# A change to a kernel

A Trainium2 kernel in raw Bass. Each change is traced through the code before it is run; then its result is given, and at the end why.

## The inputs

From the reference program:

~~~python
D_MODEL = 1024
BATCH = 1
SEQ = 2048
DEPTH = 1
CHUNK = 64
N_MIXERS = 3
PLE_DIM = 256
D_FF = 4 * D_MODEL
NORM_EPS = 1e-6
SSM_GROUP = 16
SSM_GROUPS = D_MODEL // SSM_GROUP
SSM_STATE = 64
DT_MIN = 1e-3
DT_MAX = 1e-1
CONV_WIDTH = 3
FOX_HEAD_DIM = 64
FOX_HEADS = D_MODEL // FOX_HEAD_DIM
Q_BLOCK = 128
N_SSM_LAYERS = len(range(0, DEPTH, N_MIXERS))
N_CONV_LAYERS = len(range(1, DEPTH, N_MIXERS))
N_FOX_LAYERS = len(range(2, DEPTH, N_MIXERS))
D_MIX = D_MODEL
EPS = 1e-6
NEG = -1e30
ATT_HEAD_DIM = 64
D_ATT = D_MIX // 4
ATT_HEADS = D_ATT // ATT_HEAD_DIM
ATT_LEFT_CHUNKS = 8
ATT_BAND = (ATT_LEFT_CHUNKS + 1) * CHUNK
MAX_REL = 128
N_REL = 2 * MAX_REL + 1
D_ML = D_MIX // 2
ML_HEADS = 4
ML_HEAD_DIM = D_ML // ML_HEADS
ML_CONV = 4
D_CONV = D_MIX - D_ATT - D_ML
CONV_WIDTH_2 = 31
IN_SIZES = (D_ATT, D_ATT, D_ATT, D_ATT,
            D_ML, D_ML, D_ML, D_ML, D_ML,
            ML_HEADS, ML_HEADS,
            D_CONV, D_CONV, D_CONV)
def setup_inputs(seed=0):
    out = dict(first_inputs(seed))
    for name, value in second_inputs(seed + 1).items():
        if name != "x":
            out[name + "_2"] = value
    return out
def setup_inputs(seed=0):
    import zlib
    import numpy as np
    out = dict(_drawn_inputs(seed))
    spreads = {}
    factors = {'norm_ple': 2.747, 'ssm_lam_re': 8.0, 'ml_b_i_2': 5.173}
    for name, (base, spread) in spreads.items():
        noise = np.random.default_rng([zlib.crc32(name.encode()), seed]).standard_normal(out[name].shape)
        drawn = base * np.exp(spread * noise) if base else spread * noise
        out[name] = __import__('jax').numpy.asarray(drawn.astype(out[name].dtype))
    for name, factor in factors.items():
        out[name] = (out[name] * factor).astype(out[name].dtype)
    return out
~~~

## The kernel

This version passes the check below. Parts that the changes do not touch are left out, as marked.

~~~python
from contextlib import ExitStack
import concourse.bass as bass
from concourse import mybir
ALU = mybir.AluOpType
ACT = mybir.ActivationFunctionType
AX = mybir.AxisListType
F32 = mybir.dt.float32
F32R = mybir.dt.float32r
P = 128
SEQ = 2048
D = 1024
EPS = 1e-6
# ... lines 13 to 518 left out
NB = 2
TB = SEQ // NB
KD = D // P
F_GROUPS, F_TILES = 8, 4
# ... lines 523 to 531 left out
JOB_PLE = JOB_STAT2 + 1
JOB_STAT3 = JOB_PLE + 2 * KD
JOB_FM = JOB_STAT3 + 2
JOB_GI = JOB_FM + N_FM
# ... lines 536 to 539 left out
N_COPY = N_JOB - JOB_FM
# ... lines 541 to 545 left out
before = lambda j, by_act: sum(b == by_act for b in BY_ACT[:j])
# ... lines 547 to 556 left out
def dense(nc, env, d, ctx):
# ... lines 558 to 560 left out
    X = sb("X", [P, KD, TB])
    x_at = nc.sbuf_base - KD * TB * 4
    Tt = sb("Tt", [P, KD, TB])
    t_at = nc.sbuf_base - KD * TB * 4
    AH, AL = sb("AH", [P, KD, TB], F32R), sb("AL", [P, KD, TB], F32R)
    FH, FL = sb("FH", [P, F_TILES, TB], F32R), sb("FL", [P, F_TILES, TB], F32R)
    SQ0 = nc.alloc_sbuf_tensor_at("SQ0", [P, 2, TB], F32, offset=nc.sbuf_base - 2 * F_TILES * TB * 4)
    WR = [sb(f"WR{i}", [P, TB]) for i in range(2)]
    WH = [sb(f"WH{i}", [P, TB], F32R) for i in range(2)]
    WL = [sb(f"WL{i}", [P, TB], F32R) for i in range(2)]
    SG = [sb(f"SG{i}", [P, 2, TB // 2]) for i in range(2)]
    V = [sb(f"V{i}", [P, 2, TB // 2]) for i in range(2)]
    RB = sb("RB", [P, TB])
    ones = sb("ones_d", [P, P])
    cv_n, cu_n = 2 * TB * 4, -(-2 * (C_TAPS - 1 + TB) * 4 // 32) * 32
    CV = nc.alloc_sbuf_tensor_at("CV", [P, 2, TB], F32, offset=x_at)
    CU = nc.alloc_sbuf_tensor_at("CU", [P, 2, C_TAPS - 1 + TB], F32, offset=x_at + cv_n)
    MX = nc.alloc_sbuf_tensor_at("MX", [P, 2, M_TAPS - 1 + TB], F32, offset=x_at + cv_n + cu_n)
# ... lines 579 to 587 left out
    GH = [FH[:].rearrange("p a b -> p (a b)").rearrange("p (k n) -> p k n", k=KD), None]
# ... lines 589 to 591 left out
    ps4 = [ps(f"ps_job{i}", [P, 2, TB // 2]) for i in range(4)]
    raw_loaded = [sem("raw_loaded0"), sem("raw_loaded1")]
    hi_done, raw_free = sem("w_hi_done"), sem("w_raw_free")
    job_done, sg_done, mix_done, xadd = sem("job_done"), sem("sg_done"), sem("mix_done"), sem("x_added")
# ... lines 596 to 600 left out
    gsc_done, rr_done, ms_done = sem("gsc_done"), sem("rr_done"), sem("ms_done")
# ... lines 602 to 604 left out
    with nc.Block() as block:
        @block.sync
        def _(sp):
# ... lines 608 to 618 left out
            with sp.Fori(0, NB) as tb:
                tok = sp.snap(tb * TB, min_val=0, max_val=SEQ - TB)
                for n in range(2):
                    for a, name in ((AH, "y_hi"), (AL, "y_lo")):
                        src = d[name][:, :, bass.ds(sp.snap(tok + n * (TB // 2), min_val=0, max_val=SEQ - TB // 2), TB // 2)]
                        sp.dma_start(a[:, :, n * (TB // 2):(n + 1) * (TB // 2)].bitcast(F32),
# ... lines 625 to 627 left out
                sp.dma_start(X[:], d["x_feat"][:, :, bass.ds(tok, TB)].rearrange("k p n -> p k n")).then_inc(ld_x, 16)
# ... lines 629 to 632 left out
                sp.dma_start(Tt[:, 0:2], d["p_feat"][:, :, bass.ds(tok, TB)].rearrange("k p n -> p k n")).then_inc(ld_p, 16)
# ... lines 634 to 649 left out
        def _(act):
# ... lines 651 to 664 left out
            with act.Fori(0, NB) as tb:
                job0, w0 = tb * N_JOB, tb * (N_TILE // 2)
                def gates(b):
                    for j in range(4):
                        act.wait_ge(job_done, job0 + (1 + j) + 4 * b)
                        if j % 2 == 0:
                            act.wait_ge(mix_done, 16 * tb + 2 * b + (j // 2 + 1))
                            act.activation(SG[j // 2][:], ps4[j][:], ACT.Sigmoid).then_inc(sg_done, 1)
                        whi(w0 + 2 * b + (j // 2 + 1), j % 2)
                def ple_gate(m):
                    act.wait_ge(job_done, job0 + (JOB_PLE + 2 * m + 1))
                    whi(w0 + (TILE_PLE + 4 + m) // 2, m % 2)
                    act.wait_ge(gsc_done, 8 * tb + (m + 3))
                    act.activation(SG[m % 2][:], SG[m % 2][:], ACT.Sigmoid).then_inc(sg_done, 1)
                def squares(n, k, count, gain=None):
                    act.wait_ge(xadd, N_XADD * tb + (2 + count))
# ... lines 681 to 684 left out
                def inverse_rms(job, n, out):
                    act.wait_ge(job_done, job0 + (job + 1))
                    act.activation(SG[0][:], ps4[job % 4][:], ACT.Ln, bias=eps[:]).then_inc(ln_done, 1)
# ... lines 688 to 695 left out
                def last_norms():
                    inverse_rms(JOB_STAT3, 3, SG[1][:])
# ... lines 698 to 718 left out
                def group(fg, last):
                    w1 = w0 + fg * F_TILES + TILE_MLP // 2
                    for f in range(F_TILES):
# ... lines 722 to 725 left out
                        act.activation(halves(FH[:, f]), SG[f % 2][:], ACT.Square).then_inc(fh_done, 1)
# ... lines 727 to 737 left out
                for i in range(2):
                    hi(w0 + (TILE_PLE + 2) // 2, i, FH[:, 2 + i])
# ... lines 740 to 742 left out
                for k in range(2):
                    act.copy(FH[:, k], Tt[:, k]).then_inc(ph_done, 1)
# ... lines 745 to 754 left out
                act.dma_start(d["x2"][:, :, bass.ds(tb * TB, TB)].rearrange("k p n -> p k n"), X[:]).then_inc(st_x, 16)
                tok = bass.ds(tb * TB, TB)
# ... lines 757 to 761 left out
                def take(j):
                    src, fn = ps4[(JOB_FM + j) % 4][:], ACT.Sigmoid if KINDS[j] in ("c_b", "tm_sigmoid") else ACT.Silu
                    if BY_ACT[j]:
                        act.wait_ge(job_done, job0 + (JOB_FM + j + 1))
# ... lines 766 to 772 left out
                def store(j):
# ... lines 774 to 785 left out
                    elif KINDS[j] == "gi":
                        n = j - GI_AT
                        dst, src = d["gi"][:, bass.ds(tb * TB + n * (TB // 2), TB // 2)], v[0:8, 0]
                    else:
                        g = [i for i in range(4) if TM_AT + sum(TM_JOBS[:i]) <= j][-1]
                        n = j - TM_AT - sum(TM_JOBS[:g])
                        per = TB // TM_JOBS[g]
                        dst = d["tm"][bass.ds(tb * TB + n * per, per), sum(TM_COLS[:g]):sum(TM_COLS[:g + 1])]
# ... lines 794 to 796 left out
                for j in range(N_COPY):
                    if j < N_FM:
                        act.wait_ge(job_done, job0 + (JOB_FM + j + 1))
# ... lines 800 to 803 left out
                    for g in range(3):
                        if j == TM_AT + sum(TM_JOBS[:g]):
                            act.wait_ge(job_done, job0 + (JOB_FM + j))
# ... lines 807 to 821 left out
        def _(pool):
# ... lines 823 to 834 left out
            with pool.Fori(0, NB) as tb:
# ... lines 836 to 844 left out
                with pool.Fori(0, F_GROUPS) as fg:
                    w1 = w0 + fg * (2 * F_TILES) + TILE_MLP
                    for f in range(F_TILES):
# ... lines 848 to 850 left out
                        pool.tensor_tensor(halves(FL[:, f]), V[f % 2][:], halves(FH[:, f]).bitcast(F32), ALU.subtract).then_inc(fl_done, 1)
# ... lines 852 to 854 left out
                for i in range(2):
                    lo(w0 + (TILE_PLE + 2 + i), i, FL[:, 2 + i], FH[:, 2 + i], WR[i][:])
                for k in range(2):
                    pool.wait_ge(ph_done, 2 * tb + k + 1)
                    pool.tensor_tensor(FL[:, k], Tt[:, k], FH[:, k].bitcast(F32), ALU.subtract).then_inc(pl_done, 1)
# ... lines 860 to 874 left out
        def _(dve):
            dve.memset(V[0][:, 0, 0:1], 0.0).then_inc(mix_done, 2)
            dve.memset(V[0][:, 0, 1:2], 0.0).then_inc(xadd, 2)
            dve.sem_inc(gsc_done, 2)
# ... lines 879 to 889 left out
            with dve.Fori(0, NB) as tb:
                job0 = tb * N_JOB
                def mix(job, base, m, s):
# ... lines 893 to 897 left out
                    dve.tensor_tensor(V[s][:], ps4[(job + 2 * s + 1) % 4][:], SG[s][:], ALU.mult).then_inc(mix_done, 1)
# ... lines 899 to 901 left out
                def scale_gate(m):
# ... lines 903 to 905 left out
                    dve.tensor_tensor(SG[m % 2][:], ps4[(JOB_PLE + 2 * m) % 4][:], halves(RB[:]), ALU.mult).then_inc(gsc_done, 1)
# ... lines 907 to 914 left out
                def gained(i, count, k):
                    dve.wait_ge(xadd, N_XADD * tb + (2 + count + k + 1))
# ... lines 917 to 920 left out
                def last_norms():
# ... lines 922 to 925 left out
                    dve.wait_ge(job_done, job0 + (JOB_STAT3 + 2))
                    dve.tensor_tensor(V[0][:], ps4[(JOB_STAT3 + 1) % 4][:], V[0][:], ALU.mult).then_inc(ms_done, 1)
# ... lines 928 to 950 left out
                def group(fg, last):
                    for f in range(F_TILES):
# ... lines 953 to 957 left out
                        dve.scalar_tensor_tensor(SG[f % 2][:], ps4[(JOB_MLP + f) % 4][:], 0.0, halves(RB[:]),
# ... lines 959 to 964 left out
                    for m in range(KD):
                        dve.wait_ge(job_done, job0 + fg * (F_TILES + KD) + (JOB_MLP + F_TILES + m + 1))
                        xm = halves(X[:, m])
                        dve.tensor_tensor(xm, xm, ps4[(JOB_MLP + F_TILES + m) % 4][:], ALU.add).then_inc(xadd, 1)
# ... lines 969 to 983 left out
                def convolve(j, i):
                    x, out, m0 = MX[:, i % 2], V[j % 2], MC_INC * 8 * tb + MC_INC * i + 1
                    tail = slice(TB, TB + M_TAPS - 1)
                    dve.wait_ge(mc, m0)
                    dve.wait_ge(conv_out, 8 * tb + (i + 1))
                    dve.tensor_copy(halves(x[:, M_TAPS - 1:]), ps4[(JOB_FM + j) % 4][:]).then_inc(copied, 1)
# ... lines 990 to 992 left out
                    for k in range(M_TAPS):
                        xk = halves(x[:, k:k + TB])
# ... lines 995 to 1001 left out
                def add_tap(n):
                    k, t = n // 2, n % 2
                    xk = CU[:, t, k:k + TB]
# ... lines 1005 to 1016 left out
                for j in range(N_COPY):
                    if not BY_ACT[j]:
                        dve.wait_ge(job_done, job0 + (JOB_FM + j + 1))
                    src = ps4[(JOB_FM + j) % 4]
# ... lines 1021 to 1038 left out
                dve.tensor_copy(cu_tail[:], CU[:, :, TB:]).then_inc(cu_free, 1)
        @block.tensor
        def _(pe):
# ... lines 1042 to 1048 left out
            halves_of = [slice(n * (TB // 2), (n + 1) * (TB // 2)) for n in range(2)]
            def two_by_parts(jobs, k_tiles, ah, al, wait, between=None):
                for ks in (range(k_tiles - 1), (k_tiles - 1,)):
                    for q, (slot, wh, wl) in enumerate(jobs):
                        for n, t in enumerate(halves_of):
                            for k in ks:
                                if n == 0 and q == 0:
                                    wait(k)
                                for i, (l, r) in enumerate(((wh(k), ah[:, k, t]), (wh(k), al[:, k, t]), (wl(k), ah[:, k, t]))):
                                    last = pe.matmul(ps4[slot][:, n], l, r, start=(k == 0 and i == 0),
# ... lines 1059 to 1063 left out
            def two_by_passes(jobs, k_tiles, ah, al, wait_hi, wait_lo, between=None):
                for k in range(k_tiles):
                    wait_hi(k)
                    for slot, wh, wl in jobs:
                        for n, t in enumerate(halves_of):
                            pe.matmul(ps4[slot][:, n], wh(k), ah[:, k, t], start=(k == 0), stop=False)
                            pe.matmul(ps4[slot][:, n], wl(k), ah[:, k, t], start=False, stop=False)
                if between:
                    between()
                for k in range(k_tiles):
                    wait_lo(k)
                    for slot, wh, wl in jobs:
                        for n, t in enumerate(halves_of):
                            last = pe.matmul(ps4[slot][:, n], wh(k), al[:, k, t], start=False, stop=(k == k_tiles - 1))
                        if k == k_tiles - 1:
                            last.then_inc(job_done, 1)
            def job(slot, k_tiles, wh, wl, ah, al, wait=None, wait_half=None):
                for n in range(2):
                    if wait_half:
                        wait_half(n)
                    t = slice(n * (TB // 2), (n + 1) * (TB // 2))
                    last = product(ps4[slot][:, n], k_tiles,
                                   lambda k: ((wh(k), ah[:, k, t]), (wh(k), al[:, k, t]), (wl(k), ah[:, k, t])),
                                   wait if n == 0 else None)
                last.then_inc(job_done, 1)
            def tile(s, at=0):
                return (lambda k: WH[s][:, (at + k) * P:(at + k + 1) * P]), (lambda k: WL[s][:, (at + k) * P:(at + k + 1) * P])
            def stat(slot, count, acc=RB[:]):
                pe.wait_ge(acc_done, count)
                for n in range(2):
                    last = pe.matmul(ps4[slot][:, n], ones[:], acc[:, n * (TB // 2):(n + 1) * (TB // 2)], start=True, stop=True)
                last.then_inc(job_done, 1)
            pe.wait_ge(ones_set, 1)
            with pe.Fori(0, NB) as tb:
                w0 = tb * N_TILE
                with pe.Fori(0, N_GLU // 4) as b:
                    pe.wait_ge(copied, N_BY_DVE * tb + 4)
                    pe.wait_ge(gated, N_BY_ACT * tb + 1)
                    for j in range(4):
                        pe.wait_ge(raw_free, w0 + 4 * b + (j + 3))
                        pe.wait_ge(mix_done if j % 2 else sg_done, 16 * tb + 2 * b + (j // 2 + 1))
                        job(j, KD, *tile(j % 2), AH, AL,
                            wait_half=(lambda n: pe.wait_ge(ld_y[n], 32 * tb + 32)) if j == 0 else None)
                def group(fg, first):
                    w1 = w0 + fg * (2 * F_TILES) + TILE_MLP
                    x1 = N_XADD * tb + KD * fg
                    if first:
                        pe.wait_ge(raw_free, w1 + 4)
                        pe.wait_ge(mix_done, 16 * tb + (KD - 1 + 2))
                        pe.wait_ge(sg_done, 16 * tb + (KD + 2))
                        two_by_passes([((JOB_MLP + f) % 4, *tile(f % 2)) for f in range(2)], KD, AH, AL,
                                      lambda k: pe.wait_ge(ah_done, 24 * tb + (k + 1)),
                                      lambda k: pe.wait_ge(al_done, 24 * tb + (k + 1)),
                                      lambda: stat(JOB_STAT1 % 4, 32 * tb + 8))
                    for f in range(2 if first else 0, F_TILES):
                        pe.wait_ge(raw_free, w1 + (f + 3))
                        pe.wait_ge(xadd, x1 + (f + 5 + 2))
                        if (JOB_MLP + f) % 4 == JOB_STAT1 % 4:
                            pe.wait_ge(r_done, 4 * tb + 1)
                        job((JOB_MLP + f) % 4, KD, *tile(f % 2), AH, AL)
                    pe.wait_ge(raw_free, w1 + (F_TILES + 3))
                    pe.wait_ge(relu_done, 32 * tb + 4 * fg + 2)
                    two_by_parts([((JOB_MLP + F_TILES + m) % 4, *tile(0, m * F_TILES)) for m in range(2)], F_TILES, FH, FL,
                                 lambda k: pe.wait_ge(fl_done, 32 * tb + 4 * fg + (k + 1 + 2)))
                    for m in range(2, KD):
                        if m % 2 == 0:
                            pe.wait_ge(raw_free, w1 + (F_TILES + m // 2 + 3))
                        if m < 4:
                            pe.wait_ge(relu_done, 32 * tb + 4 * fg + (m + 1))
                        else:
                            pe.wait_ge(xadd, x1 + (KD + m - 3 + 2))
                        job((JOB_MLP + F_TILES + m) % 4, F_TILES, *tile(m // 2 % 2, m % 2 * F_TILES), FH, FL)
                group(0, True)
                with pe.Fori(1, F_GROUPS) as fg:
                    group(fg, False)
                pe.wait_ge(raw_free, w0 + (TILE_PLE + 4))
                pe.wait_ge(xadd, N_XADD * tb + (2 + KD + KD * F_GROUPS))
                gate01 = [((JOB_PLE + 2 * m) % 4, *tile(m)) for m in range(2)]
                def gate_part(m, ks):
                    slot, wh, wl = gate01[m]
                    for n, t in enumerate(halves_of):
                        for k in ks:
                            if m == 0 and n == 0:
                                pe.wait_ge(al_done, 24 * tb + (8 + k + 1))
                            for i, (l, r) in enumerate(((wh(k), AH[:, k, t]), (wh(k), AL[:, k, t]), (wl(k), AH[:, k, t]))):
                                last = pe.matmul(ps4[slot][:, n], l, r, start=(k == 0 and i == 0), stop=(k == KD - 1 and i == 2))
                    return last
                for m in range(2):
                    gate_part(m, range(KD - 1))
                stat(JOB_STAT2 % 4, 32 * tb + 16)
                for m in range(KD):
                    if m < 2:
                        gate_part(m, (KD - 1,)).then_inc(job_done, 1)
                    else:
                        pe.wait_ge(raw_free, w0 + (TILE_PLE + m + 5))
                        pe.wait_ge(gsc_done, 8 * tb + (m + 1))
                        job((JOB_PLE + 2 * m) % 4, KD, *tile(m % 2), AH, AL)
                    if m == 0:
                        pe.wait_ge(raw_free, w0 + (TILE_PLE + 6))
                        pe.wait_ge(pl_done, 2 * tb + 2)
                    if m == 1:
# ... lines 1165 to 1172 stand in the diff
                        done = before(j - 4, by_act) + 1
                        if by_act:
                            pe.wait_ge(gated, N_BY_ACT * tb + (done + 1))
                        else:
                            pe.wait_ge(copied, N_BY_DVE * tb + (done + 4))
                pe.wait_ge(raw_free, w0 + (TILE_FM + 4))
                two_by_passes([((JOB_FM + j) % 4, *tile(j % 2)) for j in range(2)], KD, AH, AL,
                              lambda k: pe.wait_ge(ah_done, 24 * tb + (16 + k + 1)),
                              lambda k: pe.wait_ge(al_done, 24 * tb + (16 + k + 1)))
                for j in range(2, N_FM):
                    pe.wait_ge(raw_free, w0 + (TILE_FM + j + 3))
                    slot_read(j)
                    job((JOB_FM + j) % 4, KD, *tile(j % 2), AH, AL)
                pe.wait_ge(gl_done, 1)
                for n in range(2):
                    t = slice(n * (TB // 2), (n + 1) * (TB // 2))
                    slot_read(GI_AT + n)
                    product(ps4[(JOB_GI + n) % 4][0:8, 0], KD,
                            lambda k: ((gwh[:, k], AH[:, k, t]), (gwh[:, k], AL[:, k, t]), (gwl[:, k], AH[:, k, t]))
                            ).then_inc(job_done, 1)
                c, tiles = TM_AT, 0
                for g in range(4):
                    n = TM_COLS[g]
                    tiles += n // P
                    pe.wait_ge(raw_free, w0 + (TILE_TM + tiles + 2))
                    per = TB // P // TM_JOBS[g]
                    for j in range(TM_JOBS[g]):
                        slot_read(c)
                        out = ps4[(JOB_FM + c) % 4][:].rearrange("p a b -> p (a b)")
                        for i in range(per):
                            t = slice((j * per + i) * P, (j * per + i + 1) * P)
                            last = product(out[:, i * n:(i + 1) * n], KD,
                                           lambda k: ((AH[:, k, t], GH[g % 2][:, k, 0:n]), (AL[:, k, t], GH[g % 2][:, k, 0:n]),
                                                      (AH[:, k, t], GL[g % 2][:, k, 0:n])))
                        last.then_inc(job_done, 1)
                        c += 1
A_HEADS, A_DIM = 4, 64
A_TILES = A_HEADS * A_DIM // P
QB = 128
N_QB = SEQ // QB
WIN = 512 + QB
KT = WIN // QB
NEG = -1e30
NQ4 = 4
ROWS_AT, ROWS_STEP = 4, 2
QC = SEQ // NQ4
def attention(nc, env, d, ctx):
    sb, ps, sem = tools(nc, ctx)
    ident, eps = env["ident"], env["eps"]
    qk = sb("at_qk", [P, 2 * A_TILES, SEQ])
    z = sb("at_z", [P, A_TILES, SEQ])
    v = sb("at_v", [P, N_QB, A_HEADS * A_DIM])
    bias = sb("at_bias", [P, A_HEADS, WIN])
    gain = sb("at_gain", [P, 2])
    blk = sb("at_blk", [P, P])
    half = sb("at_half", [P, 2])
    sq = sb("at_sq", [P, 2, QC])
    lnv, rr = sb("at_ln", [P, 2, QC]), sb("at_r", [P, 2, QC])
    qs = sb("at_qs", [P, 2, 2, A_TILES, QB])
    sbv = sb("at_sb", [P, 2, WIN])
    e = sb("at_e", [P, 2, WIN])
    pT = sb("at_pT", [P, 2, KT, QB])
    mx, ng, sm, rc = (sb(f"at_{n}", [P, 2]) for n in ("mx", "ng", "sm", "rc"))
    o = sb("at_o", [P, 2, A_HEADS * A_DIM])
    om = sb("at_om", [P, 2, A_TILES, QB])
    s_ps = [ps(f"at_s_ps{i}", [P, 2, 512]) for i in range(2)]
    t_ps = ps("at_t_ps", [P, 2 * 512])
    o_ps = [ps(f"at_o_ps{i}", [P, 512]) for i in range(2)]
    x_ps = o_ps[1][:, 256:512].rearrange("p (t n) -> p t n", n=QB)
    ld_z, ld_v, ld_b, ld_g = (sem(f"at_ld_{n}") for n in ("z", "v", "b", "g"))
    ld_qk = [sem(f"at_ld_qk{k}") for k in range(2 * A_TILES)]
    blk_set, bias_set, g_done = sem("at_blk_set"), sem("at_bias_set"), sem("at_g_done")
    sq_done, ms_done, ln_done, r_done, qk_done = (sem(f"at_{n}_done") for n in ("sq", "ms", "ln", "r", "qk"))
    qs_done, s_done, b_done, n_done, e_done, t_done, p_done, pv_done, rc_done, o_done, x_done, m_done = (
        sem(f"at_{n}_done") for n in ("qs", "s", "b", "neg", "e", "t", "p", "pv", "rc", "o", "x", "m"))
    may_add, ld_cv = sem("at_may_add"), sem("at_ld_cv")
    st = [sem("at_st0"), sem("at_st1")]
    N_NORM = 2 * A_TILES * NQ4
    rows = env["rows"]
    def schedule(engine, stages, extra=None):
# ... lines 1253 to 1566 left out
    S = {n: sem(f"m_{n}_done") for n in names}
# ... lines 1568 to 2104 left out
~~~

## The check

Each version is built for the chip and then run in the instruction-level simulator with its race detector on. The run must end, and the outputs must be finite and agree with the reference within bounds. A version can fail by a data race, a semaphore race, a deadlock, NaN or inf, wrong values, a read of memory that it has not written, or a refusal by the build. The simulator fills memory that was never written with NaN and refuses most reads of bytes that still belong to an earlier tile. The race detector takes semaphore waits and drains, with what follows from them, as order. Queue order serves between TensorE's matmuls and transposes, except in the row-tile case below; on another engine it does not order a compute instruction's write after an earlier compute instruction's read, whatever the distance. It also counts as data races, when nothing orders them, two engines on one PSUM bank and 32-partition quadrant, reads included; two matmuls from different row tiles of one tiling mode into one bank and quadrant; and two Pool instructions in which different Q7 cores both read or both write the same 16 partitions, the cores being counted from each operand's start partition. A wait on an engine's compute instruction covers its earlier compute instructions. Most reads of SBUF or PSUM bytes last written under another tensor's name are refused, padding included.

## Change 1, to the kernel above

~~~diff
--- before.py
+++ after.py
@@ -1165,8 +1165,13 @@
                         pe.wait_ge(r_done, 4 * tb + 2)
                     pe.wait_ge(mix_done, 16 * tb + (KD + m + 1))
                     job((JOB_PLE + 2 * m + 1) % 4, 2, ple(FH, m), ple(FL, m), FH, FL)
+                def turn_over(slot, count):
+                    for i in range(count):
+                        pe.matmul(ps4[slot][:, i % 2], FH[:, 2, 0:P], FH[:, i % 2, 0:TB // 2], start=True, stop=True)
+                turn_over(JOB_STAT3 % 4, 32)
                 stat(JOB_STAT3 % 4, 32 * tb + 31, RB1)
                 stat((JOB_STAT3 + 1) % 4, 32 * tb + 32, RB2)
+                turn_over(JOB_FM % 4, 36)
                 def slot_read(j):
                     if j >= 4:
                         by_act = BY_ACT[j - 4]
~~~

### Trace

1. The diff has one hunk, on the PE queue, between the last PLE product and `slot_read`.
 - It defines `turn_over(slot, count)`. Each trip is a closed matmul (`start=True, stop=True`) into `ps4[slot][:, i % 2]`, with `FH[:, 2, 0:P]` stationary and `FH[:, i % 2, 0:TB // 2]` moving.
 - It calls `turn_over(JOB_STAT3 % 4, 32)` before the two stats and `turn_over(JOB_FM % 4, 36)` after them. There is no new wait or increment, and no new tensor.

2. Slots. There are 16 GLU jobs, since the mix counts give 8 pairs per block. STAT1 is issued by `between`, ahead of the first MLP jobs' `job_done` increments, so it is 16 and `JOB_MLP` is 17. The test `(JOB_MLP + f) % 4 == JOB_STAT1 % 4` then fires at f = 3. Eight groups of 12 jobs end at 112. STAT2 is 113, PLE starts at 114, STAT3 is 130 and FM is 132. The first call writes slot 2 and the second writes slot 0. The stats use slots 2 and 3.

3. Operand legality. `FH` is F32R in SBUF on both sides. K is 128, the stationary has 128 columns, and the moving operand has 512 columns. The output `[:, n]` is 512 fp32, which is 2 KiB, one bank. Trips i = 0, 1, 16 and 31 alternate banks 0 and 1 of the slot. All of this is legal.

4. Do the junk values survive? `stat` writes both halves of slot 2 with `start=True`. In slot 0, FM job 0 begins with `start=(k == 0)` on each half. The Trainium skill's PSUM page says a first matmul clears the bits and overwrites, so no sum inherits junk. No open group lives in slot 0 or 2: gate 6 (job 126, slot 2) and gate 7 (job 128, slot 0) have both stopped.

5. Is `FH` written at this point? `act.copy(FH[:, k], Tt[:, k])` fills 0 and 1. `hi(..., FH[:, 2 + i])` fills 2 and 3. PE waited `pl_done` at `2 * tb + 2` and used these bytes in the eight products. The reads are finite and under the same name for the first call.

6. Slot 2 before the first call: who still reads it? Gate 6's product is read by `scale_gate(6)` on DVE. PE's last waits are `gsc_done >= 8*tb + 8`, which with the initial 2 means gates 0 to 5, and `mix_done >= 16*tb + 16`, which with the initial 2 means 14 of this block, so PLE mixes 0 to 5. The old stat sat behind `acc_done` 31, but the new matmuls come before that wait. Could DVE still be reading slot 2?
 It depends on whether `scale_gate(6)` precedes mix 5 on the DVE queue. If so, the wait on mix 5 covers it. The calls are left out. `SG[m % 2]` is double-buffered, and PE's gate m asks only for scale m-2, so running scale m+1 ahead of mix m fits the counts. That would close the race, but the printed lines do not prove it.

7. Slot 0 before the second call. Its reader is `scale_gate(7)`. PE has passed `acc_done` at `32*tb + 31` and `32*tb + 32`, the sums over X after all eight PLE additions. Addition 7 needs mix 7, which needs the sigmoid of scaled gate 7. The read is finished.

8. Who overwrites `FH` during the calls? `SQ0` is allocated at `nc.sbuf_base - 2 * F_TILES * TB * 4`, 32 KiB back, exactly the start of `FH`, so it covers `FH[:, 0:2]`. If the last norm's squares went there, the second call would read another name's bytes. The body of `squares` is left out. Squares that follow the additions of x during PLE would meet PE still reading `FH[:, 0:2]` up to job 129, so they fit a different buffer, and the name `SQ0` fits the first norm.

9. `GH[0]` also aliases `FH`. Its weight tiles come after the FM tiles in the raw ring, whose conversions follow FM `job_done` values. The skill's TensorE page says matmuls complete in program order, so an FM increment covers both calls. Next block's `FH` writes come later still.

10. Semaphores: nothing was added, every job count is unchanged, and the stats increment once each. There is no new wait to block on.

11. Weighing: no certain fault is visible. The riskiest access is the first write to slot 2 against `scale_gate(6)`, closed by `pe.wait_ge(mix_done, 16 * tb + (KD + m + 1))` if the scale runs one ahead. Next is `SQ0` over `FH`. The forecast is a pass, with a data race as the main alternative.

Verdict before the run: it passes the check (chance of passing: 61 in 100).

### Result

The version failed with a data race.

~~~text
PsumBankConflict: PSUM bank conflict (core 0): PE WRITE(ps_job2) and the earlier DVE READ(ps_job2) both use PSUM bank 4, partitions 0-31, and nothing orders them: the earlier instruction is DVE instruction #658 and engine PE is only synchronized with DVE instructions through #656.
Prior Instruction I-5425 : DVE TensorTensor wait:S[mix_done]>=R[DVE_tmp_5380] out=[dt.float32@SG0_set:[[1024, 128], [1, 1024]]] in=[dt.float32@ps_job2_set:[[1024, 128], [1, 1024]], dt.float32@RB_set:[[1024, 128], [1, 1024]]] op=AluOpType.mult  update:S[gsc_done]++1
Current Instruction I-7968 :  PE Matmult out=[dt.float32@ps_job2_set:[[1024, 128], [1, 512]]] in=[dt.float32r@FH_set:[[4096, 128], [1, 512]], dt.float32r@FH_set+2048:[[4096, 128], [1, 128]]] start_tensor_calc=True stop_tensor_calc=True tile_size=(128, 128) tile_position=(0, 0) 
~~~

## Trying a fix

Step 6 found it: I-5425, DVE #658, is the `scale_gate` multiply reading `ps_job2`; PE's order reaches only #656. I-7968 is the first `turn_over` matmul. Scale 6 brings `gsc_done` to 8*tb + 9; PE last waited for 8. The repair must wait for 9.

~~~diff
--- before.py
+++ after.py
@@ -1169,4 +1169,5 @@
                     for i in range(count):
                         pe.matmul(ps4[slot][:, i % 2], FH[:, 2, 0:P], FH[:, i % 2, 0:TB // 2], start=True, stop=True)
+                pe.wait_ge(gsc_done, 8 * tb + (KD + 1))
                 turn_over(JOB_STAT3 % 4, 32)
                 stat(JOB_STAT3 % 4, 32 * tb + 31, RB1)
~~~

Scale 6 increments `gsc_done` to 8*tb + 9, counting the initial 2, so the wait orders its read of slot 2 before the first matmul. Gate 6 is already issued, so no circular wait appears; scale 7's later increment follows on the same DVE queue. Slot 0 is covered by the `acc_done` waits. The remaining risk is a left-out write to `FH[:, 0:2]` through `SQ0` during or between the calls. A pass is likelier. Chance of passing: 83 in 100.

The patched version passed the check.

The run confirms that the added wait on `gsc_done` orders gate 6's read before the first junk matmul, and that no other fault showed; the patched version was not run on a chip. It cures the fault and keeps all 68 matmuls of each block. The first call can no longer start before that read has finished. That the `acc_done` waits cover slot 0 rests on left-out lines, though the run reported no conflict there.

## Why change 1 failed

The deciding rule stands in the check and on the Trainium skill's PSUM page: a TensorE write and a VectorE read of one bank and quadrant must be ordered. Before the change, the first write to slot 2 after gate 6 was inside `stat`, behind `pe.wait_ge(acc_done, count)`; the junk matmuls ran ahead of it. A chip is exposed too: an overlap raises `PSUM_COLLISION` and corrupts reads, and an earlier write replaces gate 6.

The trace in hindsight. Step 6 found the exact pair and counted both waits correctly. It then left the race open on a guess that `scale_gate(6)` precedes mix 5. Step 11 called this "closed by" the `mix_done` wait "if the scale runs one ahead", so a condition was used as a closure.

The printed waits speak only weakly against it. Before gate m, PE has already waited at value m-1 for `mix_done` covering mixes up to m-3. Had scale m-2 run ahead of mix m-3, the wait `pe.wait_ge(gsc_done, 8 * tb + (m + 1))` would be redundant from m = 3 on; at m = 2 there is no mix m-3, and gate 2 needs it in either order. Its presence for every m from 2 on may hint that mix waits do not cover that scale, but it is not proof. The message settles it: PE had waited for mix 5, yet its order reached only DVE #656, and the scale is #658, so scale 6 follows mix 5. With both counts short of gate 6, the race was the better forecast.

Step 7 rests on an inferred chain behind `acc_done`. The run of the patched version reports no conflict for slot 0. Step 8's `SQ0` suspicion applies to the patched version as well, and its run reports nothing there.

To carry over. When matmuls are inserted ahead of a helper that begins with a wait, count PE's waits made before the insertion against the last access to that PSUM slot by another engine. An order that is only compatible with the counts does not close the race.
